# A change to a kernel

A Trainium2 kernel in raw Bass. Each change is traced through the code before it is run; then its result is given, and at the end why.

## The inputs

From the reference program:

~~~python
D_MODEL = 1024
BATCH = 1
SEQ = 256
DEPTH = 4
CHUNK = 64
QBLOCK = 128
ROPE_THETA = 10000.0
EPS = 1e-6
N_MIXERS = 3
N_A = (DEPTH + 2) // 3
N_B = (DEPTH + 1) // 3
N_C = DEPTH // 3
A_WIDTH = D_MODEL
CONV_WIDTH = 3
B_HEADS = 16
B_HEAD_DIM = 64
B_WIDTH = B_HEADS * B_HEAD_DIM
IDX_HEADS = 8
IDX_DIM = 64
IDX_ROPE_DIM = 32
TOPK_MAX = 256
B_IN_COLS = 4 * B_WIDTH + IDX_HEADS * IDX_DIM + IDX_DIM + IDX_HEADS
C_HEADS = 16
C_Q_LORA = 384
C_KV_LORA = 256
C_NOPE = 64
C_ROPE = 32
C_V = 64
C_QK = C_NOPE + C_ROPE
C_WIDTH = C_HEADS * C_V
C_IN_COLS = C_Q_LORA + C_KV_LORA + C_ROPE + C_WIDTH
DEPTH_2 = 2
N_MIXERS_2 = 2
EXPAND = 2
D_INNER = EXPAND * D_MODEL
POOL_WINDOWS = (2, 4, 8, 16)
N_POOL_GROUPS = len(POOL_WINDOWS)
POOL_GROUP_DIM = D_INNER // N_POOL_GROUPS
SB_HEADS = 16
SB_QK_DIM = 64
SB_V_DIM = D_INNER // SB_HEADS
SB_QK_WIDTH = SB_HEADS * SB_QK_DIM
Q_BLOCK = 128
RMS_EPS = 1e-6
N_POOL_LAYERS = (DEPTH_2 + 1) // 2
N_SB_LAYERS = DEPTH_2 // 2
def setup_inputs(seed=0):
    out = dict(first_inputs(seed))
    for name, value in second_inputs(seed + 1).items():
        if name != "x":
            out[name + "_2"] = value
    return out
def setup_inputs(seed=0):
    import zlib
    import numpy as np
    out = dict(_drawn_inputs(seed))
    spreads = {}
    factors = {'b_norm': 2.781,
     'b_q_norm': 8.0,
     'b_k_norm': 8.0,
     'c_norm': 8.0,
     'c_q_lat_norm': 8.0,
     'c_kv_lat_norm': 8.0,
     'c_q_norm': 8.0,
     'c_k_norm': 8.0,
     'norm_g_2': 4.042,
     'pool_scale_2': 7.192,
     'norm_f_2': 2.712}
    for name, (base, spread) in spreads.items():
        noise = np.random.default_rng([zlib.crc32(name.encode()), seed]).standard_normal(out[name].shape)
        drawn = base * np.exp(spread * noise) if base else spread * noise
        out[name] = __import__('jax').numpy.asarray(drawn.astype(out[name].dtype))
    for name, factor in factors.items():
        out[name] = (out[name] * factor).astype(out[name].dtype)
    return out
~~~

## The kernel

This version passes the check below. Parts that the changes do not touch are left out, as marked.

~~~python
from contextlib import ExitStack
import numpy as np
import concourse.bass as bass
from concourse import mybir
F32 = mybir.dt.float32
F32R = mybir.dt.float32r
I32 = mybir.dt.int32
ACT = mybir.ActivationFunctionType
ALU = mybir.AluOpType
ds = bass.ds
P = 128
D = 1024
T = 256
NK = D // P
# ... lines 15 to 26 left out
A0, B0, C0, A1, P0, S0, END = 0, 10, 22, 32, 42, 58, 74
# ... lines 28 to 59 left out
def build(nc, a, out):
    ctx = ExitStack()
    with ctx:
# ... lines 63 to 75 left out
        xh, xl = put("xh", [P, NK, T], F32R), put("xl", [P, NK, T], F32R)
# ... lines 77 to 81 left out
        arena = put("arena", [P, 48, T])
# ... lines 83 to 94 left out
        vB = at("vB", [P, NT, 1024], F32, arena_at + 16 * tile_bytes)
        vC = at("vC", [P, NT, 1024], F32, arena_at + 32 * tile_bytes)
# ... lines 97 to 148 left out
        acc = ctx.enter_context(nc.psum_tensor("acc", [P, 4, 512], F32))
# ... lines 150 to 186 left out
        def k_square(e):
            return arena[:, 44 + e % 4, :]
# ... lines 189 to 192 left out
        def turned_out(i):
            if i % 2 and i < 8:
                return "turn_out_v", i // 2 + 1
            return "turn_out_a", i // 2 + 1 if i < 9 else i - 3
        def turn_out(i):
            t = 16 + 2 * i if i < 8 else 2 * (i - 8)
            return arena[0:96, t:t + 2, :], (G_CK if i < 8 else G_CQ)
# ... lines 200 to 207 left out
        def stick_bank(half, t):
            return aux[:, t, :] if half else stick_banks(0)[t]
# ... lines 210 to 219 left out
        for i, (kind, g) in enumerate(POOL_UNITS):
            if kind == "mix":
                shapes[P0 + i] = (4, 512)
        for first in (A0 + 8, B0 + 10, C0 + 8, A1 + 8):
            shapes[first] = shapes[first + 1] = (4, 1024)
        for first in (P0 + 12, S0 + 12):
            for u in range(first, first + 4):
                shapes[u] = (4, 1024)
        def unit_shape(u):
            return shapes.get(u, (8, 512))
# ... lines 230 to 241 stand in the diff
                        for q in range(4) for i, n in (((first + q) // 2, (first + q) % 2),)}
        STICK_VALUES = {2: 0, 9: 3, 11: 4}
        STICK_TAKES = {4: 1, 7: 2, 14: 5}
        STICK_SILUS = {6: 1, 8: 2, 15: 3}
        def free_slot(eng, u):
            eng.wait_ge(lo_ready, 2 * u - 2)
        @block.sync
        def _(sp):
            def load(u, pieces):
# ... lines 251 to 254 left out
            def slot(u, k, c):
# ... lines 256 to 258 left out
            def plain(u, w, k0, c0):
# ... lines 260 to 264 left out
                load(u, [(slot(u, k, c)[:, ka:ka + kn, ca:ca + cn], rows(w, k0 + ka, kn, c0 + ca, cn))
                         for ka, kn, ca, cn in cuts])
            def conv_layer(u0, j):
# ... lines 268 to 276 left out
                def step(b, f, guard):
                    dst = slot(b, 8, 512)
# ... lines 279 to 283 left out
                if u0 == 0:
# ... lines 285 to 290 left out
                    step(1, 3, 4)
                else:
                    for b in range(2):
                        step(b, b, 2 * (u0 + b) - 2)
                with sp.Fori(2 if u0 == 0 else 1, 4) as i:
                    for b in range(2):
                        step(b, i * 2 + b, i * 4 + 2 * (u0 + b) - 2)
# ... lines 298 to 301 left out
            for half in range(2):
                c = slice(512 * half, 512 * half + 512)
                for t in range(NT):
                    sp.dma_start(xrow[:, t, c], a["x"][0, t * P:(t + 1) * P, c]).then_inc(sem(f"x_in{half}"), 16)
            conv_layer(A0, 0)
            w = a["b_w_in"][0]
            for n, c in enumerate((4096, 4608, 0, 1024, 512, 1536, 2048, 3072, 2560, 3584)):
# ... lines 309 to 323 left out
            for i, (kind, j) in enumerate(POOL_UNITS):
# ... lines 325 to 330 left out
            for n, c in enumerate((0, 2, 1, 3, 8, 4, 5, 9, 10, 6, 7, 11)):
# ... lines 332 to 342 left out
        def _(act):
# ... lines 344 to 372 left out
            def split_quarter(u, q):
                if q == 0:
                    act.wait_ge(landed[u % 2], 64 * (u // 2))
                    act.wait_ge(unit_done, u - 1)
                c = half_cut(u)[1] // 4
                ins = A(whi[u % 2][:, c * q:c * q + c], raw[u % 2][:, c * q:c * q + c], ACT.Copy)
                if q % 2:
                    ins.then_inc(hi_ready, 1)
                elif u == C0 + 7 and q == 0:
                    ins.then_inc(sem("quarter_hi"), 1)
            def split(u, part=(0, 1)):
                cut, end = half_cut(u)
                if 0 in part:
# ... lines 386 to 389 left out
                if 1 in part:
                    split_half(u % 2, cut, end)
            def renorm(m, gain):
                if gain is not None:
                    for n in range(NK):
                        act.wait_ge(sem("x_ready"), 4 * m + n // 2 + 1)
                        A(xh[:, n, :], xT[:, n, :], ACT.Copy, scale=G[:, gain + n:gain + n + 1])\
# ... lines 397 to 399 left out
                for n in range(2):
                    act.wait_ge(sem("x_ready"), 4 * m + 2 * n + 2)
                    A(arena[:, 4 * n:4 * n + 4, :], xT[:, 4 * n:4 * n + 4, :], ACT.Square)\
# ... lines 403 to 414 left out
            def conv_layer(u0, m):
                cgS, zr, sz, yA = (arena[:, n, :] for n in (10, 12, 14, 17))
                def step(b, i, j, u):
# ... lines 418 to 425 left out
                    act.wait_ge(sem("y_ready"), y0 + j + 1)
                    A(yh[:, ds(j, 1), :], yA, ACT.Copy).then_inc(sem("yh_ready"), 1)
                y0 = y_count[0]
                ky = 0 if m == 0 else 8
                for b in range(2):
                    step(b, 0, b, u0 + b)
                with act.Fori(1, 4) as i:
                    for b in range(2):
                        step(b, i, i * 2 + b, i * 2 + (u0 + b))
# ... lines 435 to 472 left out
            def token_out(e):
                for j in (2 * e, 2 * e + 1):
                    act.wait_ge(sem("turned"), j + 1)
                    t0, t = TOKEN_TILES[e], j % 2
                    A(arena[:, t0:t0 + 4, t * P:t * P + P], turned_bank(j).rearrange("p (n t) -> p n t", n=4), ACT.Copy)\
# ... lines 478 to 494 left out
            A(arena[:, 36, :], aux[:, 0, 0:T], ACT.Copy).then_inc(sem("ki_out"), 1)
# ... lines 496 to 526 left out
            def values(v, u, n, s):
                act.wait_ge(unit_done, u + 1)
                for t in range(NT):
                    A(v[:, t, 512 * n:512 * n + 512], acc[:, 2 * s + t, :], ACT.Copy,
                      scale=rT[:, 4 + t:5 + t]).then_inc(sem("v_ready"), 1)
            values(vB, B0 + 6, 0, 0)
            split(B0 + 8, (1,))
            token_out(4)
            def silu(t, n, count):
                act.wait_ge(sem("z_raw"), count)
                A(arena[:, t:t + n, :], arena[:, t:t + n, :], ACT.Silu).then_inc(sem("z_ready"), 1)
            tanhs = [0]
            def half_tanh(t, count):
                act.wait_ge(sem("z_raw"), count)
                if tanhs[0]:
                    act.wait_ge(sem("z_half"), tanhs[0])
                tanhs[0] += 1
                A(tz[:, :, :], arena[:, t:t + 2, :], ACT.Tanh).then_inc(sem("tanh_ready"), 1)
            def softmax_heads(layer):
# ... lines 546 to 554 stand in the diff
                            act.wait_ge(sem("logits"), h0 + i + 1)
                            A(L[:, 0:P], L[:, 0:P], ACT.Exp, bias=st[:, 0:1], scale=nf[:, i:i + 1], accum_out=st[:, 2:3])\
                                .then_inc(sem("exp_ready"), 1)
                            A(L[:, P:W384], L[:, P:W384], ACT.Exp, bias=st[:, 1:2],
                              scale=nf[:, HEADS + i:HEADS + i + 1], accum_out=st[:, 3:4]).then_inc(sem("exp_ready"), 1)
# ... lines 560 to 568 stand in the diff
                            if h >= 2:
                                act.wait_ge(sem("pv_done"), h0 + h - 1)
                            A(work[:, 2 + h % 2, :], aux[:, 2 + h % 2, 0:W384], ACT.Copy)\
# ... lines 572 to 582 stand in the diff
            split(C0)
            renorm(2, G_C)
            split(C0 + 1)
            def latent_square(t, bank, lo, hi, n):
                A(lat_scrap[:, t, n, 0:hi - lo], acc[:, bank, lo:hi], ACT.Square, accum_out=lss[:, 2 * n + t:2 * n + t + 1])\
                    .then_inc(sem("lat_sq"), 1)
            def turn_copy(i):
                act.wait_ge(sem("head_turned"), i + 1)
                dst, gain = turn_out(i)
                A(dst, heads96(turn_bank(i)), ACT.Copy, scale=G[0:96, gain:gain + 1]).then_inc(sem("turn_out_a"), 1)
# ... lines 593 to 616 left out
            for i, n in enumerate((3, 4, 0, 1, 2)):
# ... lines 618 to 622 left out
            for c in range(4):
# ... lines 624 to 628 left out
                A(vC[:, 0, 256 * c:256 * c + 256].rearrange("p (h d) -> p h d", d=64), src[:, :, 64:128], ACT.Copy)\
# ... lines 630 to 665 left out
            split_quarter(C0 + 7, 0)
            turn_copy(10)
            split_quarter(C0 + 7, 1)
# ... lines 669 to 683 left out
            for i, (kind, g) in enumerate(POOL_UNITS):
                if kind == "x":
                    split(P0 + i + 2)
                elif kind == "z":
# ... lines 688 to 690 left out
                    act.wait_ge(sem("z_raw"), 4 + g + 1)
                    A(arena[:, 39:43, :], arena[:, 39:43, :], ACT.Silu).then_inc(sem("z_ready"), 1)
                else:
# ... lines 694 to 698 left out
                    y_high(y_count[0], dst, arena[:, 39:43, :])
# ... lines 700 to 713 left out
            values(vS, S0 + 5, 0, 1)
            nc.scalar.preload_act_table_set("natural_log_exp_and_others")
            A(sums_r[:, :], cst[:, C_ONE:C_TRI + P], ACT.Copy).then_inc(sem("sums_ready"), 1)
            def stick_split(slot):
                if slot in STICK_SPLITS:
                    split_quarter(*STICK_SPLITS[slot])
            def stick_value(f):
                n = FILLERS[f][1]
                act.wait_ge(unit_done, S0 + 7 + f)
                for t in range(NT):
                    A(vS[:, t, 512 * n:512 * n + 512], stick_banks(f)[t], ACT.Copy, scale=rT[:, 4 + t:5 + t])\
                        .then_inc(sem("v_ready"), 1)
# ... lines 726 to 755 left out
            def final_square(t, half):
                n = 2 * t + half
                act.wait_ge(sem("out_psum"), n + 1)
                A(final_scrap[:, t, HALVES[half]], stick_bank(half, t), ACT.Square, accum_out=lss[:, n:n + 1])\
# ... lines 760 to 780 left out
        def _(dve):
# ... lines 782 to 795 left out
            def split_quarter(u, q):
                if u == C0 + 7 and q == 0:
                    dve.wait_ge(sem("quarter_hi"), 2)
                elif q % 2 == 0 or (u == C0 + 7 and q == 1):
                    dve.wait_ge(hi_ready, 2 * u + 1 + q // 2)
                c = half_cut(u)[1] // 4
                c = slice(c * q, c * q + c)
                ins = TT(wlo[u % 2][:, c], raw[u % 2][:, c], whi[u % 2][:, c].bitcast(F32), ALU.subtract)
                if q % 2:
                    ins.then_inc(lo_ready, 1)
                elif u == C0 + 7 and q == 0:
                    ins.then_inc(sem("quarter_lo"), 1)
            def split(u, part=(0, 1)):
                cut, end = half_cut(u)
                if 0 in part:
                    dve.wait_ge(hi_ready, 2 * u + 1)
                    split_half(u % 2, 0, cut)
                if 1 in part:
                    dve.wait_ge(hi_ready, 2 * u + 2)
                    split_half(u % 2, cut, end)
            def renorm(m, gain):
                for c in range(5):
# ... lines 818 to 831 left out
                    if c and gain is not None:
                        dve.wait_ge(sem("x_ready"), 4 * m + c)
                        for n in (2 * c - 2, 2 * c - 1):
                            dve.wait_ge(sem("xh_ready"), 8 * m + n + 1)
                            STT(xl[:, n, :], xT[:, n, :], G[:, gain + n:gain + n + 1], xh[:, n, :].bitcast(F32),
# ... lines 837 to 839 left out
            def token_squares(m):
                dve.wait_ge(sem("sq_ready"), 2 * m + 2)
                me.link(TT(arena[:, 0:4, :], arena[:, 0:4, :], arena[:, 4:8, :], ALU.add))
                me.link(TT(arena[:, 0:2, :], arena[:, 0:2, :], arena[:, 2:4, :], ALU.add))
                TT(arena[:, 0, :], arena[:, 0, :], arena[:, 1, :], ALU.add).then_inc(sem("sq_sum"), 1)
# ... lines 845 to 866 left out
            def take(u, t, name, scale=None, s=None, space=acc):
                dve.wait_ge(unit_done, u + 1)
                for c in range(2):
                    src, dst = two(space[:, 2 * (u % 2 if s is None else s) + c, :]), arena[:, t + 2 * c:t + 2 * c + 2, :]
                    if scale is None:
                        ins = TT(dst, src, rb, ALU.mult)
                    else:
                        ins = STT(dst, src, scale, rb, ALU.mult, ALU.mult)
                ins.then_inc(sem(name), 1)
# ... lines 876 to 886 left out
            def conv_layer(u0, j2, k):
                cgS, u0t, zr, bgr, sz, c1, g, yA = (arena[:, n, :] for n in (10, 11, 12, 13, 14, 15, 16, 17))
# ... lines 889 to 891 left out
                def step(b, j, u):
# ... lines 893 to 908 left out
                for b in range(2):
                    step(b, b, u0 + b)
                with dve.Fori(1, 4) as i:
                    me.enter(i, 1, 6)
                    for b in range(2):
                        step(b, i * 2 + b, i * 2 + (u0 + b))
# ... lines 915 to 984 left out
            def index_head(h):
                dve.wait_ge(sem("idx_relu"), h + 1)
                for t, (lo, hi) in enumerate(((0, P), (P, W384))):
# ... lines 988 to 1043 left out
            split_quarter(B0 + 8, 2)
            take(B0 + 7, 24, "z_raw", 0.5)
            split_quarter(B0 + 8, 3)
            dve.wait_ge(sem("picked"), 2)
            halves = [0]
            def half_silu(t):
                halves[0] += 1
                dve.wait_ge(sem("tanh_ready"), halves[0])
                STT(arena[:, t:t + 2, :], tz[:, :, :], 1.0, arena[:, t:t + 2, :], ALU.add, ALU.mult)\
                    .then_inc(sem("z_half"), 1)
            def gate(t, z0, o, n, gates):
                dve.wait_ge(sem("pv_done"), n)
                dve.wait_ge(sem("z_half"), gates)
                dve.wait_ge(sem("yl_ready"), gate_n[0])
                TT(ytmp[:, :], o, arena[:, z0 + t, :], ALU.mult).then_inc(sem("y_ready"), 1)
                gate_n[0] += 1
# ... lines 1060 to 1066 stand in the diff
                    if i >= 4:
                        dve.wait_ge(sem("pt_psum"), h0 + i - 3)
                    for n, (lo, hi) in enumerate(((0, P), (P, W384))):
                        ins = V.tensor_tensor_reduce(L[:, lo:hi], S[:, lo:hi], bias[:, lo:hi], -1.0, 3.0e38,
                                                     ALU.add, ALU.min, st[:, n:n + 1])
                    me.link(ins)
                    by = fqB.rearrange("p (t h) -> p h t", t=NT)[:, i, :]
                    TT(st[:, 0:2], st[:, 0:2], by, ALU.mult).then_inc(sem("logits"), 1)
                def division(h):
                    dve.wait_ge(sem("exp_ready"), 2 * (h0 + h) + 2)
                    L, st = logit_buf(h)
                    me.link(V.reciprocal(st[:, 2:4], st[:, 2:4]))
                    for n, (lo, hi) in enumerate(((0, P), (P, W384))):
                        ins = TS(L[:, lo:hi], L[:, lo:hi], st[:, 2 + n:3 + n], None, ALU.mult)
                    ins.then_inc(sem("p_ready"), 1)
                for j in range(HEADS // 2 + 2):
# ... lines 1083 to 1107 stand in the diff
            split(C0 + 1)
            def turn_copy(i):
                dve.wait_ge(sem("head_turned"), i + 1)
                dst, gain = turn_out(i)
                TS(dst, heads96(turn_bank(i)), G[0:96, gain:gain + 1], None, ALU.mult).then_inc(sem("turn_out_v"), 1)
            def latent_low(n):
                gain = G_KVL + n - 3 if n >= 3 else G_QL + n
                STT(yl[:, n, :], aux_tile(n - 3) if n >= 3 else acc_tile(1, n), G[:, gain:gain + 1],
                    yh[:, n, :].bitcast(F32), ALU.mult, ALU.subtract).then_inc(sem("latl_ready"), 1)
            split(C0 + 2, (0,))
# ... lines 1118 to 1144 left out
            take(C0 + 2, 40, "z_raw", 0.5, s=1, space=aux)
# ... lines 1146 to 1160 left out
            for c in range(4):
# ... lines 1162 to 1166 left out
                V.tensor_copy(vC[:, 1, 256 * c:256 * c + 256].rearrange("p (h d) -> p h d", d=64), src[:, :, 64:128])\
# ... lines 1168 to 1215 left out
            TT(q, q, qturn_v[:, :, :], ALU.add).then_inc(sem("q_done_v"), 1)
            split_quarter(C0 + 7, 0)
            q_factor(0)
            split_quarter(C0 + 7, 1)
# ... lines 1220 to 1234 left out
            def pool_y_low(g):
# ... lines 1236 to 1238 left out
                TT(lo[:, rows, :], arena[:, 39:43, :], hi[:, rows, :].bitcast(F32), ALU.subtract)\
                    .then_inc(sem("yl_ready"), 1)
            for i, (kind, g) in enumerate(POOL_UNITS):
# ... lines 1242 to 1250 left out
                elif kind == "z":
# ... lines 1252 to 1255 left out
                    for c in range(2):
                        ins = TT(arena[:, 39 + 2 * c:41 + 2 * c, :], psum[c], rb, ALU.mult)
                    ins.then_inc(sem("z_raw"), 1)
                else:
                    dve.wait_ge(sem("z_ready"), g + 1)
                    for n in range(4):
                        c = G_PS + 4 * ORDER[g] + n
                        ins = STT(arena[:, 39 + n, :], acc_tile(i % 2, n), G[:, c:c + 1], arena[:, 39 + n, :],
# ... lines 1264 to 1274 left out
            take(S0, 0, "sb_raw", 0.125)
            split(S0 + 2)
            take(S0 + 1, 8, "sb_raw")
            split(S0 + 3)
            take(S0 + 2, 4, "sb_raw", 0.125)
            split(S0 + 4)
            take(S0 + 3, 12, "sb_raw")
            split(S0 + 5)
            take(S0 + 4, 32, "z_raw")
            split(S0 + 6)
            dve.wait_ge(sem("stick_in"), 16)
            def stick_take(f):
                dve.wait_ge(unit_done, S0 + 7 + f)
                t = 32 + 4 * FILLERS[f][1]
                for c in range(2):
                    ins = TT(arena[:, t + 2 * c:t + 2 * c + 2, :], two(stick_banks(f)[c]), rb, ALU.mult)
                ins.then_inc(sem("z_raw"), 1)
            def stick_split(slot):
                if slot in STICK_SPLITS:
                    split_quarter(*STICK_SPLITS[slot])
            def stick_gate(h):
# ... lines 1296 to 1299 left out
                TT(ytmp[:, :], acc[:, 0, c:c + T], arena[:, 32 + h, :], ALU.mult).then_inc(sem("y_ready"), 1)
# ... lines 1301 to 1334 left out
            def weighted(t, half):
                dve.wait_ge(sem("final_sq"), 2 * t + half + 1)
                TT(yrow[:, t, HALVES[half]], stick_bank(half, t), gain_f[:, HALVES[half]], ALU.mult)\
                    .then_inc(sem("weighted"), 1)
            for t in range(NT):
                part, ms, f, scratch = lss[:, 4 + t:5 + t], rT[:, t:t + 1], rT[:, 4 + t:5 + t], rT[:, 6 + t:7 + t]
                dve.wait_ge(sem("final_sq"), 2 * t + 1)
                me.link(TS(part, lss[:, 2 * t:2 * t + 1], 1.0 / D, EPS, ALU.mult, ALU.add))
                weighted(t, 0)
                dve.wait_ge(sem("final_sq"), 2 * t + 2)
                STT(ms, lss[:, 2 * t + 1:2 * t + 2], 1.0 / D, part, ALU.mult, ALU.add).then_inc(sem("ms_ready"), 1)
# ... lines 1346 to 1353 left out
        def _(pool):
# ... lines 1355 to 1360 left out
            for n, name in enumerate(("b_q_norm", "b_k_norm")):
                pool.dma_start(gain_b[:, n, :], a[name].broadcast_to([P, 64])).then_inc(sem("gain_in"), 16)
            for n, name in enumerate(("c_q_norm", "c_k_norm")):
# ... lines 1364 to 1370 left out
            def conv_layer(k):
                cgS, u0t, zr, bgr, sz, c1, g, yA = (arena[:, n, :] for n in (10, 11, 12, 13, 14, 15, 16, 17))
# ... lines 1373 to 1377 left out
                y0 = yl_n[0]
                with pool.Fori(0, 8) as j:
# ... lines 1380 to 1384 left out
                    pool.wait_ge(sem("yh_ready"), j + (y0 + 1))
# ... lines 1386 to 1391 left out
            def angles(ang, k_, part_, turned):
                for s, quarter in ((0, 0.25), (1, 0.0)):
                    w_ = turned(s)
                    me.link(TS(k_, ang, float(1 / (2 * np.pi)), quarter, ALU.mult, ALU.add))
# ... lines 1396 to 1398 left out
                    for part in TWO_PI:
                        me.link(TS(part_, k_, -part, None, ALU.mult))
                        me.link(TT(w_, src, part_, ALU.add))
                        src = w_
                    if quarter:
                        me.link(TS(w_, w_, float(np.pi / 2), None, ALU.add))
                    TS(w_, w_, -PI_SAFE, PI_SAFE, ALU.max, ALU.min).then_inc(sem("angle_ready"), 1)
            def token_squares(m):
                pool.wait_ge(sem("sq_ready"), 2 * m + 2)
                me.link(TT(arena[:, 0:4, :], arena[:, 0:4, :], arena[:, 4:8, :], ALU.add))
                me.link(TT(arena[:, 0:2, :], arena[:, 0:2, :], arena[:, 2:4, :], ALU.add))
                TT(arena[:, 0, :], arena[:, 0, :], arena[:, 1, :], ALU.add).then_inc(sem("sq_sum"), 1)
# ... lines 1411 to 1421 left out
            for n in range(2):
                for half in range(2):
                    c, other = slice(32 * half, 32 * half + 32), slice(32 - 32 * half, 64 - 32 * half)
                    TT(qk_tab[:, n, 0, :, c], cosB, by_token(gain_b[:, n, c]), ALU.mult).then_inc(sem("tab_ready"), 1)
                    TT(qk_tab[:, n, 1, :, c], sinB, by_token(gain_b[:, n + 2 * (half == 0), other]), ALU.mult)\
                        .then_inc(sem("tab_ready"), 1)
            for half in range(2):
                c = slice(16 * half, 16 * half + 16)
                nc.gpsimd.tensor_copy(idx_tab[:, 0, :, c], cosI).then_inc(sem("tab_ready"), 1)
                TS(idx_tab[:, 1, :, c], sinI, 1.0 if half else -1.0, None, ALU.mult).then_inc(sem("tab_ready"), 1)
# ... lines 1432 to 1435 left out
            for n in range(2):
                for half in range(2):
                    c, other = slice(16 * half, 16 * half + 16), slice(16 - 16 * half, 32 - 16 * half)
                    TT(c_tab[:, n, 0, :, c], cosI, by_token(gain_c[:, n, c]), ALU.mult)
                    ins = TT(c_tab[:, n, 1, :, c], sinI, by_token(gain_c[:, n + 2 * (half == 0), other]), ALU.mult)
# ... lines 1441 to 1486 left out
            for g in range(2):
                for t in range(NT - g):
# ... lines 1489 to 1494 left out
                    TT(q, q, qturn[:, :, :], ALU.add).then_inc(sem("q_done"), 1)
                    pool.wait_ge(sem("q_done"), 2 * g + t + 1)
# ... lines 1497 to 1530 left out
        def _(pe):
# ... lines 1532 to 1540 left out
            def unit(u, tiles, h, l, before=None, k0=0, first=True, part=None):
                K, C = unit_shape(u)
                wh, wl = w_view(u, K, C)
                ka, kn = part or (0, K)
                for k in range(ka, ka + kn):
                    if u < 2 and k % 4 == 0:
                        pe.wait_ge(sem("first_lo"), 2 * u + k // 4 + 1)
                    if u < 2 and k % 4 == 2:
                        pe.wait_ge(lo_ready, 2 * u + k // 4 + 1)
                    if u == C0 + 7 and k in (0, 2):
                        pe.wait_ge(lo_ready if k else sem("quarter_lo"), 2 * u + 1 if k else 2)
                    elif u >= 2 and k == 0:
                        pe.wait_ge(lo_ready, 2 * u + 1)
                    if u >= 2 and k == (K + 1) // 2:
                        pe.wait_ge(lo_ready, 2 * u + 2)
                    if before:
                        before(k)
                    for n, (o, c, m) in enumerate(tiles):
                        ins = three(o, wh[:, k, c:c + m], wl[:, k, c:c + m], h[:, k0 + k, :], l[:, k0 + k, :],
                                    first and k == 0 and n % 2 == 0)
                if ka + kn == K:
                    ins.then_inc(unit_done, 1)
            def in_tiles(s):
                return [(acc_tile(s, n), P * n, P) for n in range(4)]
# ... lines 1565 to 1571 left out
            def square_sums(m):
                if m < 6:
                    pe.wait_ge(sem("sq_sum"), m + 1)
                for n in range(1 if m < 6 else NK):
# ... lines 1576 to 1579 left out
                    for t in range(NT):
                        ins = mm(aux[:, 0, t:t + 1], arena[:, n, t * P:t * P + P], ones[:, 0:1],
# ... lines 1582 to 1595 left out
            def out_unit(u, k0, h, l, wait, first):
                unit(u, [(aux_tile(n), P * n, P) for n in range(NK)], h, l, wait, k0=k0, first=first)
# ... lines 1598 to 1632 left out
            def out_pair(u, y0):
                out_unit(u, 0, yh, yl, lambda kt: pe.wait_ge(sem("yl_ready"), y0 + kt + 1), True)
                last_out_unit(u + 1, 4, yh, yl, lambda: pe.wait_ge(sem("yl_ready"), y0 + 8))
            def conv_layer(u0, m, k, y0):
                unit(u0, in_tiles(0), xh, xl, x_wait(m))
                unit(u0 + 1, in_tiles(1), xh, xl, spread_late(m))
                whv, wlv = zip(*(w_view(b, 8, 512) for b in range(2)))
                with pe.Fori(1, 4) as i:
                    for b in range(2):
                        pe.wait_ge(sem("acc_free"), i * 2 + (8 * k + b - 1))
                        for kt in range(8):
                            if kt in (0, 4):
                                pe.wait_ge(lo_ready, i * 4 + (2 * (u0 + b) + 1 + kt // 4))
                            for n in range(4):
                                ins = three(acc_tile(b, n), whv[b][:, kt, P * n:P * n + P],
                                            wlv[b][:, kt, P * n:P * n + P], xh[:, kt, :], xl[:, kt, :],
                                            kt == 0 and n % 2 == 0)
                        ins.then_inc(unit_done, 1)
                out_pair(u0 + 8, y0)
            conv_layer(A0, 0, 0, 0)
            def token_unit(u, before=None, part=(0, 8)):
                k_, c_ = unit_shape(u)
                wh, wl = w_view(u, k_, c_)
                for k in range(part[0], part[0] + part[1]):
# ... lines 1657 to 1662 left out
                    for t in range(NT):
                        tok = slice(t * P, t * P + P)
                        ins = three(acc[:, 2 * (u % 2) + t, 0:c_], xh[:, k, tok], xl[:, k, tok], wh[:, k, :],
                                    wl[:, k, :], k == 0)
                if sum(part) == 8:
# ... lines 1668 to 1684 left out
            unit(B0 + 1, [(acc[0:72, 2, 0:T], 0, 72)], xh, xl)
            def taken(name, count):
                pe.wait_ge(sem(name), count)
# ... lines 1688 to 1702 left out
            def index_scores(h):
# ... lines 1704 to 1710 left out
                mm(o[:, 0:P], arena[rows, t, 0:P], arena[rows, 36, 0:P], True)
                mm(o[:, P:W384], arena[rows, t, P:T], arena[rows, 36, :], True).then_inc(sem("idx_s"), 1)
# ... lines 1713 to 1740 left out
            unit(B0 + 7, in_tiles(1), xh, xl, turn_at({6: 4}))
            def v_unit(u, s, k0=0, kn=8):
                wh, wl = w_view(u, 8, 512)
                for k in range(k0, k0 + kn):
                    if k in (0, 4):
                        pe.wait_ge(lo_ready, 2 * u + 1 + k // 4)
                    for t in range(NT):
                        tok = slice(t * P, t * P + P)
                        ins = three(acc[:, 2 * s + t, :], xh[:, k, tok], xl[:, k, tok], wh[:, k, :],
# ... lines 1750 to 1775 stand in the diff
                    pe.wait_ge(lo_ready, 2 * u + 1 + k // 2)
                pe.wait_ge(sem("yl_ready"), y0 + k + 1)
                for n in range(4):
                    c = slice(512 * half + P * n, 512 * half + P * n + P)
                    ins = three(attention_tile(4 * half + n), wh[:, k, c], wl[:, k, c], yh[:, k, :], yl[:, k, :],
                                k == 0 and n % 2 == 0)
                if k == 3 and half == 1:
# ... lines 1783 to 1797 stand in the diff
                elif i >= 14:
                    taken(*turned_out(i - 2))
                g = i % 8 // 4
                o, src = turn_bank(i), (kfull if i < 8 else qraw)[2 * g:2 * g + 2]
                for n in range(2):
# ... lines 1803 to 1809 stand in the diff
                        if j:
                            pe.wait_ge(sem("logits"), h0 + 2 * j)
                        if layer == 1:
                            taken(*turned_out(max(8 + j, 9)))
                        for i in (2 * j, 2 * j + 1):
# ... lines 1815 to 1820 stand in the diff
                        if t:
                            pe.wait_ge(sem("y_ready"), 8 + 8 * layer + t)
                        if layer == 0 and t in (0, 4):
                            taken("v_ready", 2 + t // 2)
                        if layer == 1 and t == 0:
                            taken(*turned_out(15))
                        for n, (c, p) in enumerate(((0, slice(0, T)), (P, slice(T, W384)))):
                            for h in (2 * t, 2 * t + 1):
                                o = acc[64 * (h % 2):64 * (h % 2) + 64, 0, T * (t % 2):T * (t % 2) + T]
# ... lines 1830 to 1836 stand in the diff
                        for h in (2 * j - 2, 2 * j - 1):
                            pe.wait_ge(sem("p_ready"), h0 + h + 1)
                            if h >= 2:
                                pe.wait_ge(sem("pt_ready"), h0 + h - 1)
                            for n in range(3):
# ... lines 1842 to 1851 stand in the diff
                for n in range(NK):
                    c = slice(P * n, P * n + P)
                    for k in range(4):
                        ins = three(attention_tile(n), wh[:, k, c], wl[:, k, c], yh[:, 4 + k, :], yl[:, 4 + k, :], False)
                    if n % 2 and n < NK - 1:
                        ins.then_inc(sem("out_bank"), 1)
                ins.then_inc(unit_done, 1)
# ... lines 1859 to 1865 stand in the diff
                    square_sums(2)
            def latent_turns(k):
                if k == 2:
                    spread(2)
                if k == 6:
                    taken("lat_a", 1)
                    taken("lat_v", 1)
                    for n in (3, 4, 0, 1, 2):
                        for t in range(NT):
# ... lines 1875 to 1880 left out
            unit(C0 + 2, [(aux_tile(4 + n), P * n, P) for n in range(4)], xh, xl, latent_turns)
# ... lines 1882 to 1891 left out
            for e in range(8):
                if e == 2:
                    taken("z_raw", 3)
# ... lines 1895 to 1899 left out
            for e in range(8):
# ... lines 1901 to 1905 left out
                ins = latent_event(8 + e, u, 0, 3, c, W384)
                ins.then_inc(sem(q_signal(e)[0]), 1)
                if e == 5:
                    taken("k_done", 2)
                    for i in range(4):
                        turn_heads(i)
            taken("k_done", 4)
            for i in range(4, 8):
                turn_heads(i)
# ... lines 1915 to 1926 stand in the diff
                x_wait(4)(k)
                if k == 5:
                    square_sums(4)
                if k == 7:
                    spread(4)
            for i, (kind, g) in enumerate(POOL_UNITS):
                if i >= 2:
                    kind2, g2 = POOL_UNITS[i - 2]
                    taken(*{"x": ("xb_taken", 2 * g2 + 2), "z": ("z_raw", 4 + g2 + 1),
# ... lines 1936 to 1938 left out
                unit(P0 + i, in_tiles(i % 2), *((ph, pl) if kind == "mix" else (xh, xl)),
# ... lines 1940 to 1945 left out
            unit(S0, in_tiles(0), xh, xl, x_wait(5))
            unit(S0 + 1, in_tiles(1), xh, xl, spread_late(5))
            taken("sb_raw", 1)
            unit(S0 + 2, in_tiles(0), xh, xl)
            taken("sb_raw", 2)
            unit(S0 + 3, in_tiles(1), xh, xl)
            taken("sb_raw", 3)
            unit(S0 + 4, in_tiles(0), xh, xl)
            taken("sb_raw", 4)
            v_unit(S0 + 5, 1)
            q, k = pair(0), pair(8)
            def stick_seed(half):
                pe.wait_ge(sem("x_ready"), 24)
                for t in range(NT):
                    for n in range(4):
                        nc.tensor.matmul(stick_bank(half, t)[:, P * n:P * n + P], xT[:, 4 * half + n, t * P:t * P + P], ident,
                                         is_transpose=True, start=n == 0, stop=False, skip_group_check=True)
            def stick_out(u, kt, half, tiles=range(NT)):
                wh, wl = w_view(u, 4, 1024)
                if half == 0 and kt % 2 == 0:
# ... lines 1966 to 1969 left out
                if h == 0:
                    stick_seed(half)
                for t in tiles:
                    tok = slice(t * P, t * P + P)
                    ins = three(stick_bank(half, t), hi[:, tok], lo[:, tok], wh[:, kt, HALVES[half]], wl[:, kt, HALVES[half]],
                                False)
                if kt == 3 and half == 1 and u < S0 + 15:
# ... lines 1977 to 1998 left out
            def stick_values(*heads):
                if heads[0]:
                    pe.wait_ge(sem("y_ready"), 36 + heads[0])
                else:
                    taken("z_raw", 9)
                for n, h in enumerate(heads):
                    pe.wait_ge(sem("a_ready"), h + 1)
                    pe.wait_ge(sem("v_ready"), 4 + 2 * (h // 4 + 1))
# ... lines 2007 to 2010 left out
            FREED = (("z_raw", 9), ("v_ready", 6), ("v_ready", 8), ("z_raw", 10), ("z_raw", 11), ("v_ready", 10))
            def stick_piece(p):
                f, kt = p // 8, p % 8
                if f >= 6:
                    if p == 48:
                        taken("v_ready", 12)
# ... lines 2017 to 2024 left out
                for n in range(NT if FILLERS[f][0] == "v" else 4):
                    if FILLERS[f][0] == "v":
                        tok = slice(n * P, n * P + P)
                        ins = three(bank[n], xh[:, kt, tok], xl[:, kt, tok], wh[:, kt, :], wl[:, kt, :], kt == 0)
                    else:
                        c = slice(P * n, P * n + P)
                        ins = three(bank[n // 2][:, n % 2 * T:n % 2 * T + T], wh[:, kt, c], wl[:, kt, c], xh[:, kt, :],
                                    xl[:, kt, :], kt == 0 and n % 2 == 0)
# ... lines 2033 to 2060 left out
            for kt in range(4):
                for half in range(2):
                    stick_out(S0 + 14, kt, half)
            pe.wait_ge(sem("y_ready"), 52)
            for t in range(NT):
                for half in range(2):
                    for kt in range(4):
                        stick_out(S0 + 15, kt, half, (t,))
# ... lines 2069 to 2089 left out
~~~

## The check

Each version is built for the chip and then run in the instruction-level simulator with its race detector on. The run must end, and the outputs must be finite and agree with the reference within bounds. A version can fail by a data race, a semaphore race, a deadlock, NaN or inf, wrong values, a read of memory that it has not written, or a refusal by the build. The simulator fills memory that was never written with NaN and refuses most reads of bytes that still belong to an earlier tile.

## Change 1, to the kernel above

~~~diff
--- before.py
+++ after.py
@@ -230,12 +230,25 @@
         def half_cut(u):
             k, c = unit_shape(u)
             return (k + 1) // 2 * c, k * c
-        def quarters(u, halves):
-            return {step: tuple((u, 2 * half + n) for n in range(2)) for half, step in enumerate(halves)}
-        SPARSE_SPLITS = {**quarters(B0 + 9, (0, 1)), **quarters(B0 + 10, (2, 3)), **quarters(B0 + 11, (5, 8))}
-        MLA_SPLITS = {0: ((C0 + 7, 2), (C0 + 7, 3)), **quarters(C0 + 8, (2, 3)), **quarters(C0 + 9, (5, 8))}
-        SPARSE_TANH = {0: (24,), 1: (26,), 4: (28,), 5: (30,)}
-        MLA_TANH = {1: (40,), 2: (42,), 4: (44,), 5: (46,)}
+        def by_slot(*placed):
+            table = {}
+            for slots, what in placed:
+                for n, s in enumerate(slots):
+                    table.setdefault(s, []).append(what(n))
+            return table
+        def quarter(u, q0=0):
+            return lambda n: (u, q0 + n)
+        HIGHS = (by_slot(((0, 0, 1, 1), quarter(B0 + 9)), ((4, 9, 11, 13), quarter(B0 + 10)), ((17, 17, 23, 23), quarter(B0 + 11))),
+                 by_slot(((0, 3), quarter(C0 + 7, 2)), ((3, 8, 9, 11), quarter(C0 + 8)), ((12, 15, 25, 26), quarter(C0 + 9))))
+        TANHS = (by_slot(((0, 3, 17, 21), lambda n: 24 + 2 * n)), by_slot(((3, 5, 18, 21), lambda n: 40 + 2 * n)))
+        LOWS = (by_slot(((0, 0, 1, 4), quarter(B0 + 9)), ((8, 13, 16, 20), quarter(B0 + 10)), ((31, 32, 36, 36), quarter(B0 + 11))),
+                by_slot(((0, 4), quarter(C0 + 7, 2)), ((9, 13, 15, 20), quarter(C0 + 8)), ((32, 34, 35, 38), quarter(C0 + 9))))
+        HALF_SILUS = (by_slot(((4, 8, 24, 28), lambda n: 24 + 2 * n)), by_slot(((4, 8, 24, 28), lambda n: 40 + 2 * n)))
+        Z_TAKES = (21, 16)
+        V_PIECES = (by_slot(((0, 0, 0, 0, 3, 3, 3, 3), int)), {})
+        TURNS = ({}, by_slot(((0, 0, 4, 4), lambda n: 12 + n)))
+        Z_PIECES = (by_slot(((6, 6, 6, 9, 12, 12, 15, 15), int)), by_slot(((1, 2, 4, 4, 6, 9, 12, 12), int)))
+        OUT_PIECES = (by_slot(((19, 19, 19, 23, 23, 26, 28, 28), int)), by_slot(((15, 15, 19, 23, 23, 26, 29, 29), int)))
         FILLERS = (("v", 1), ("z", 1), ("z", 2), ("v", 2), ("v", 3), ("z", 3))
         FILLS = (3, 4, 3, 4, 3, 4, 3, 4, 3, 4, 3, 3, 3, 3, 3, 4)
         STICK_SPLITS = {2 * i + n: (S0 + 7 + j, q) for j, first in enumerate((0, 5, 9, 14, 19, 23, 28))
@@ -546,9 +559,15 @@
                 h0 = HEADS * layer
                 y_count[0] += 8
                 nc.scalar.preload_act_table_set("exp_and_others")
+                def beside(slot):
+                    if layer == 0 and slot == 3:
+                        values(vB, B0 + 8, 1, 1)
+                    for u, q in HIGHS[layer].get(slot, ()):
+                        split_quarter(u, q)
+                    for t in TANHS[layer].get(slot, ()):
+                        half_tanh(t, 2 * layer + 1 + (t >= (44 if layer else 28)))
                 for j in range(HEADS // 2 + 1):
-                    if layer == 0 and j == 2:
-                        values(vB, B0 + 8, 1, 1)
+                    beside(3 * j)
                     for i in (2 * j, 2 * j + 1):
                         if i < HEADS:
                             L, st = logit_buf(i)
@@ -560,9 +579,7 @@
                     if layer == 1 and j < 2:
                         turn_copy(12 + 2 * j)
                         turn_copy(13 + 2 * j)
-                    if j == 8:
-                        for u, q in (SPARSE_SPLITS, MLA_SPLITS)[layer][j]:
-                            split_quarter(u, q)
+                    beside(3 * j + 1)
                     if j:
                         for h in (2 * j - 2, 2 * j - 1):
                             act.wait_ge(sem("pt_psum"), h0 + h + 1)
@@ -572,11 +589,7 @@
                                 .then_inc(sem("pt_ready"), 1)
                     if j >= 2:
                         y_high(8 + 8 * layer + j - 1, yh[:, j - 2, :], ytmp[:, :])
-                    if j < 8:
-                        for u, q in (SPARSE_SPLITS, MLA_SPLITS)[layer].get(j, ()):
-                            split_quarter(u, q)
-                    for t in (SPARSE_TANH, MLA_TANH)[layer].get(j, ()):
-                        half_tanh(t, 2 * layer + 1 + (t >= (44 if layer else 28)))
+                    beside(3 * j + 2)
                 y_high(16 + 8 * layer, yh[:, 7, :], ytmp[:, :])
             softmax_heads(0)
             nc.scalar.preload_act_table_set("natural_log_exp_and_others")
@@ -1060,7 +1073,13 @@
             gate_n = [8]
             def softmax_heads(layer, bias, z0):
                 h0 = HEADS * layer
-                splits = (SPARSE_SPLITS, MLA_SPLITS)[layer]
+                def beside(slot):
+                    for u, q in LOWS[layer].get(slot, ()):
+                        split_quarter(u, q)
+                    for t in HALF_SILUS[layer].get(slot, ()):
+                        half_silu(t)
+                    if slot == Z_TAKES[layer]:
+                        take((B0 + 9, C0 + 7)[layer], (28, 44)[layer], "z_raw", 0.5, s=1)
                 def minima(i):
                     (L, st), S = logit_buf(i), aux[:, i % 2, :]
                     dve.wait_ge(sem("s_psum"), h0 + i + 1)
@@ -1083,25 +1102,17 @@
                     if j < HEADS // 2:
                         minima(2 * j)
                         minima(2 * j + 1)
-                    for t in (SPARSE_TANH, MLA_TANH)[layer].get(j - 1, ()):
-                        half_silu(t)
-                    if j == 9:
-                        for u, q in splits[8]:
-                            split_quarter(u, q)
+                    beside(4 * j)
                     if j >= 2:
                         t = j - 2
                         gate(t, z0, acc[:, 0, T * (t % 2):T * (t % 2) + T], h0 + 2 * t + 2, 4 * layer + t // 2 + 1)
+                    beside(4 * j + 1)
                     for n in range(2):
-                        if layer == 0 and j == 4 and n:
-                            take(B0 + 9, 28, "z_raw", 0.5)
-                        if j - 1 in splits and j < 9:
-                            split_quarter(*splits[j - 1][n])
                         if j < HEADS // 2:
                             division(2 * j + n)
+                        beside(4 * j + 2 + n)
                     if layer == 1 and j == 0:
                         q_factor(1)
-                    if layer == 1 and j == 3:
-                        take(C0 + 7, 44, "z_raw", 0.5)
             softmax_heads(0, pick, 24)
             split(C0)
             renorm(2, G_C)
@@ -1750,26 +1761,23 @@
                                     wl[:, k, :], k == 0)
                 if k0 + kn == 8:
                     ins.then_inc(unit_done, 1)
-            def sparse_filler(f):
-                if f < 4:
-                    if f == 0:
+            def beside_heads(layer, slot):
+                for i in TURNS[layer].get(slot, ()):
+                    turn_heads(i)
+                for k in V_PIECES[layer].get(slot, ()):
+                    if k == 0:
                         taken("z_raw", 1)
-                    v_unit(B0 + 8, 1, 2 * f, 2)
-                if 5 <= f < 9:
-                    if f == 5:
-                        taken("v_ready", 4)
-                    unit(B0 + 9, in_tiles(1), xh, xl, part=(2 * (f - 5), 2))
-                out_filler(f, 0)
-            def out_filler(f, layer):
-                u, y0, at = (C0 + 8, 16, (9, 11, 12, 13)) if layer else (B0 + 10, 8, (10, 11, 12, 13))
-                if f == at[0]:
-                    taken("z_raw", 2 * layer + 2)
-                if f in at:
-                    attention_out(u, y0, at.index(f), 0)
-                if 15 <= f < 17:
-                    if f == 15:
+                    v_unit(B0 + 8, 1, k, 1)
+                for k in Z_PIECES[layer].get(slot, ()):
+                    if k == 0:
+                        taken(*(turned_out(11) if layer else ("v_ready", 4)))
+                    unit((B0 + 9, C0 + 7)[layer], in_tiles(1), xh, xl, part=(k, 1))
+                for n in OUT_PIECES[layer].get(slot, ()):
+                    if n == 0:
+                        taken("z_raw", 2 * layer + 2)
+                    if n == 4:
                         taken("logits", HEADS * layer + HEADS)
-                    attention_out(u, y0, f - 15, 1)
+                    attention_out((B0 + 10, C0 + 8)[layer], 8 + 8 * layer, n % 4, n // 4)
             def attention_out(u, y0, k, half):
                 wh, wl = w_view(u, 4, 1024)
                 if k % 2 == 0:
@@ -1783,15 +1791,6 @@
                     ins.then_inc(unit_done, 1)
             def attention_tile(n):
                 return acc_tile(1, n) if n < 4 else aux_tile(n - 4)
-            def mla_filler(f):
-                if f in (0, 2):
-                    turn_heads(12 + f)
-                    turn_heads(13 + f)
-                if f in (1, 3, 5, 6):
-                    if f == 1:
-                        taken(*turned_out(11))
-                    unit(C0 + 7, in_tiles(1), xh, xl, part=(2 * (1, 3, 5, 6).index(f), 2))
-                out_filler(f, 1)
             def turn_heads(i):
                 if 4 <= i < 12:
                     taken(*turned_out(i - 4))
@@ -1803,7 +1802,7 @@
                     for t in range(NT):
                         ins = nc.tensor.transpose(o[0:96, T * n + t * P:T * n + t * P + P], src[t][:, 2 * (i % 4) + n, :], ident)
                 ins.then_inc(sem("head_turned"), 1)
-            def paired_heads(layer, q, k, v, filler):
+            def paired_heads(layer, q, k, v):
                 h0 = HEADS * layer
                 for j in range(HEADS // 2 + 2):
                     if j < HEADS // 2:
@@ -1815,6 +1814,7 @@
                             mm(aux[:, i % 2, 0:P], q(i)[:, 0:P], k(i)[:, 0:P], True)
                         for i in (2 * j, 2 * j + 1):
                             mm(aux[:, i % 2, P:W384], q(i)[:, P:T], k(i), True).then_inc(sem("s_psum"), 1)
+                    beside_heads(layer, 3 * j)
                     if j >= 2:
                         t = j - 2
                         pe.wait_ge(sem("pt_ready"), h0 + 2 * t + 2)
@@ -1830,7 +1830,7 @@
                                 ins = mm(o[:, c:T], v[:, n, 64 * h:64 * h + 64], work[:, 2 + h % 2, p], n == 0)
                                 if n:
                                     ins.then_inc(sem("pv_done"), 1)
-                    filler(2 * j)
+                    beside_heads(layer, 3 * j + 1)
                     if layer == 0 and j == 1:
                         taken("tok_out", 10)
                     if 1 <= j <= HEADS // 2:
@@ -1842,10 +1842,8 @@
                                 ins = nc.tensor.transpose(aux[:, 2 + h % 2, n * P:n * P + P],
                                                           logit_buf(h)[0][:, n * P:n * P + P], ident)
                             ins.then_inc(sem("pt_psum"), 1)
-                    filler(2 * j + 1)
+                    beside_heads(layer, 3 * j + 2)
             def attention_last_out(u, y0):
-                for k in range(2, 4):
-                    attention_out(u, y0, k, 1)
                 wh, wl = w_view(u + 1, 4, 1024)
                 pe.wait_ge(lo_ready, 2 * u + 4)
                 pe.wait_ge(sem("yl_ready"), y0 + 8)
@@ -1859,7 +1857,7 @@
             def pair(t0):
                 return lambda h: arena[64 * (h % 2):64 * (h % 2) + 64, t0 + h // 2, :]
             taken("tok_out", 6)
-            paired_heads(0, pair(0), pair(8), vB, sparse_filler)
+            paired_heads(0, pair(0), pair(8), vB)
             attention_last_out(B0 + 10, 8)
             def sums_late(k):
                 if k == 4:
@@ -1915,12 +1913,7 @@
             taken("q_done", 2)
             for i in range(8, 12):
                 turn_heads(i)
-            def mla_heads_filler(f):
-                if f == 0:
-                    taken("q_done", 3)
-                    taken("q_done_v", 1)
-                mla_filler(f)
-            paired_heads(1, lambda h: arena[0:96, h, :], lambda h: arena[0:96, 16 + h, :], vC, mla_heads_filler)
+            paired_heads(1, lambda h: arena[0:96, h, :], lambda h: arena[0:96, 16 + h, :], vC)
             attention_last_out(C0 + 8, 16)
             conv_layer(A1, 3, 1, 24)
             def pool_first(k):
~~~

### Trace

1. Hunks in order.
   - Tables: the `quarters`, `SPARSE_*` and `MLA_*` tables become slot tables `HIGHS, TANHS, LOWS, HALF_SILUS, Z_TAKES, V_PIECES, TURNS, Z_PIECES, OUT_PIECES`.
   - ScalarE: `beside(3*j..3*j+2)` places `values(vB, B0 + 8, 1, 1)`, high quarters (`whi`, `hi_ready`) and tanhs (`tz`, `tanh_ready`).
   - VectorE: `beside(4*j..4*j+3)` places low quarters (`wlo`, `lo_ready`), half silus (`z_half`) and the z take (acc banks 2 and 3, `z_raw`).
   - TensorE: `sparse_filler`, `out_filler` and `mla_filler` become `beside_heads`. `attention_last_out` loses its k = 2, 3 calls.
   - `mla_heads_filler` disappears with its two waits.

2. `by_slot` by hand: `((0, 0, 4, 4), lambda n: 12 + n)` gives {0: [12, 13], 4: [14, 15]}. `Z_PIECES[1]` is {1: [0], 2: [1], 4: [2, 3], 6: [4], 9: [5], 12: [6, 7]}, all eight k in order. `OUT_PIECES[0]` is {19: [0, 1, 2], 23: [3, 4], 26: [5], 28: [6, 7]}; `n % 4, n // 4` gives four k for half 0, then four for half 1. That replaces the two calls removed from `attention_last_out`.

3. Is any new placement circular? Layer 0, first trips: TensorE runs V pieces 0–3 at slot 0 and 4–7 at slot 3 (j = 1, after `logits` 2). ScalarE's `values` at its slot 3 waits for that unit, and TensorE waits `v_ready` 4 only at slot 6. ScalarE's second tanh (slot 3) waits `z_half` 1, which VectorE gives at slot 4, after minima 2 and 3. Those minima need `s_psum`, which TensorE issues at j = 1 before slot 3. No cycle there.

4. Layer 0, middle trip: the z unit ends at TensorE slot 15 (j = 5, after `logits` 10). VectorE takes it at slot 21 (j = 5). ScalarE's high quarter of B0+11 and tanh of tile 28 stand at slot 17 (j = 5), after exps 10 and 11. VectorE reaches slot 21 through gate t = 3, which needs `pv_done` 8 from TensorE's j = 5, fed by `pt_ready` 8 from ScalarE's j = 4. TensorE's out piece k = 2 at slot 19 (j = 6) is preceded by the low quarter at VectorE slot 20 (j = 5). These close.

5. Layer 0, end: gate t = 4 at j = 6 wants `z_half` 3, and `beside(24)` runs `half_silu(28)` just before it. Gate t = 6 at j = 8 wants 4, placed at slot 28 (j = 7). Out piece 4 at slot 23 (j = 7) waits `logits` 16 before using the aux tiles; the last score matmuls are already issued at j = 7, so VectorE can reach that count.

6. Layer 1, z unit: piece k = 0 waits `quarter_lo` 2, k = 2 waits `lo_ready` 2u+1 and k = 4 waits 2u+2. The last low quarter is at VectorE slot 4 (j = 1), against TensorE slot 6 (j = 2). The unit ends at slot 12 (j = 4), and VectorE takes it at slot 16 (j = 4) from `s=1`. ScalarE's tanh of tile 44 at slot 18 wants `z_raw` 4, which that take gives. `taken(*turned_out(11))`, `turn_out_a` 8, is kept at k = 0.

7. The removed block: before, `mla_heads_filler(0)` ran `taken("q_done", 3)` and `taken("q_done_v", 1)`, then `mla_filler(0)` called `turn_heads(12)` and `turn_heads(13)`. Now `beside_heads(1, 0)` calls them directly. Does anything else carry these waits? In `turn_heads(12)`, `if 4 <= i < 12` is false and `elif i >= 14` is false, so it waits on nothing. For 14, the wait is `turned_out(12)` = `turn_out_a` 9, a copy that follows the turn itself.

8. What do those turns read? `g = i % 8 // 4` is 4 // 4 = 1, and `src = qraw[2*g:2*g+2]`, so group 1 of the raw queries, both token tiles. GpSimd's loop `for g in range(2): for t in range(NT - g)` ends with `TT(q, q, qturn[:, :, :], ALU.add).then_inc(sem("q_done"), 1)`: counts 1 and 2 are group 0, count 3 is group 1, t = 0. The remaining tile is VectorE's `TT(q, q, qturn_v[:, :, :], ALU.add).then_inc(sem("q_done_v"), 1)`. The removed counts are exactly the completions of group 1.

9. Could an earlier TensorE wait cover it? The last is `taken("q_done", 2)`, which GpSimd raises before starting group 1, t = 0. Then come turns 8–11 on group 0. Inside `paired_heads` at j = 0, `taken(*turned_out(max(8 + j, 9)))` is `turned_out(9)` = ("turn_out_a", 6), the ScalarE copy of head turn 9, gated by `head_turned` 10. That copy depends on TensorE's own group 0 turn. The score matmuls at j = 0 have no `logits` wait, and slot 0 follows immediately.

10. Could the weight split order VectorE's part? The low quarter of C0+7 comes after the `q_done_v` add, and TensorE waits `quarter_lo` at piece k = 0. That piece is at slot 1, after turns 12 and 13 at slot 0, and it would not cover GpSimd's tile anyway. Some ScalarE lines before copy 9 are left out; no printed line ties them to `q_done` 3 or `q_done_v` 1.

11. So TensorE's transposes read `qraw` group 1 while the in-place adds of GpSimd and VectorE may be running or not yet issued. The Trainium skill's architecture page says engines run in parallel and synchronise only through semaphores, and calls unsynced concurrent access to the same memory a hazard. The rotary sum could also be missed, giving wrong scores, but the unordered read and write come first.

12. Weighing: the slot tables traced without a cycle and the unit pieces are complete. The loss of the two waits is unconditional in layer 1 at slot 0, on every schedule. The forecast is a data race on the raw query tile between the transposes of turns 12 and 13 and the final query adds; wrong values would follow only if the race went unreported.

Verdict before the run: it fails with a data race (chance of passing: 4 in 100).

### Result

The version deadlocked.

~~~text
DeadlockException: Deadlock detected!
simulate(): machine quiescent with 44 timeline(s) still parked — deadlock:
  core 0 I-2478: parked on SemWait { wait: SyncWait { sync_type: semaphore, id: 102, ant_name: Some("hi_ready"), wait_mode: sem_ge_imm, wait_value: Some(41), wait_reg: None }, receive_overhead_ns: 7 }
  core 0 I-300: parked on SemWait { wait: SyncWait { sync_type: semaphore, id: 103, ant_name: Some("lo_ready"), wait_mode: sem_ge_imm, wait_value: Some(42), wait_reg: None }, receive_overhead_ns: 0 }
  core 0 I-4079: parked on SemWait { wait: SyncWait { sync_type: semaphore, id: 137, ant_name: Some("yh_ready"), wait_mode: sem_ge_imm, wait_value: Some(9), wait_reg: None }, receive_overhead_ns: 35 }
[cut]
~~~

## Trying a fix

`hi_ready` 41 is 2u+1 for u = B0+10 = 20: VectorE's low quarter 0, placed by `LOWS[0]` at slot 8. ScalarE raises it only with quarter 1, at its slot 9. Before that, its j = 2 `y_high` needs `y_ready` 9 from gate t = 0, which VectorE runs after `beside(8)`. That closes a circle. `yh_ready` 9 is that `y_high`'s missing signal; `lo_ready` 42 is likely the load of unit 22. The message is cut.

The low quarter must follow the gate. Slot 9 does this and leaves ScalarE's table alone; layer 1 already pairs low slot 9 with high slot 8.

Steps 7 to 9 name a separate slip: turn 12 lost `q_done` 3 and `q_done_v` 1. Both return before it.

~~~diff
--- before.py
+++ after.py
@@ -242,5 +242,5 @@
                  by_slot(((0, 3), quarter(C0 + 7, 2)), ((3, 8, 9, 11), quarter(C0 + 8)), ((12, 15, 25, 26), quarter(C0 + 9))))
         TANHS = (by_slot(((0, 3, 17, 21), lambda n: 24 + 2 * n)), by_slot(((3, 5, 18, 21), lambda n: 40 + 2 * n)))
-        LOWS = (by_slot(((0, 0, 1, 4), quarter(B0 + 9)), ((8, 13, 16, 20), quarter(B0 + 10)), ((31, 32, 36, 36), quarter(B0 + 11))),
+        LOWS = (by_slot(((0, 0, 1, 4), quarter(B0 + 9)), ((9, 13, 16, 20), quarter(B0 + 10)), ((31, 32, 36, 36), quarter(B0 + 11))),
                 by_slot(((0, 4), quarter(C0 + 7, 2)), ((9, 13, 15, 20), quarter(C0 + 8)), ((32, 34, 35, 38), quarter(C0 + 9))))
         HALF_SILUS = (by_slot(((4, 8, 24, 28), lambda n: 24 + 2 * n)), by_slot(((4, 8, 24, 28), lambda n: 40 + 2 * n)))
@@ -1764,4 +1764,7 @@
             def beside_heads(layer, slot):
                 for i in TURNS[layer].get(slot, ()):
+                    if i == 12:
+                        taken("q_done", 3)
+                        taken("q_done_v", 1)
                     turn_heads(i)
                 for k in V_PIECES[layer].get(slot, ()):
~~~

At slot 9 gate t = 0 has already raised `y_ready` 9, so ScalarE finishes j = 2 and raises `hi_ready` 41. The next need, `hi_ready` 42 at slot 16, is met by ScalarE slot 13 after exps 8 and 9. The restored waits stand at j = 0 before turn 12, as before the change. Recounting both layers' tables shows no other circle. The remaining risk is a bank or tile conflict resting on left-out lines, so passing is likely. Chance of passing: 86 in 100.

The patched version passed the check.

The run confirms that slot 9 breaks the circle and that the repaired tables of both layers finish; the patched version was not run on a chip. The patch cures the fault and gives up only the low quarter's place ahead of gate 0. By the printed lines ScalarE's quarter 1 at slot 7 would cure it too (not run), so "The low quarter must follow the gate" is too strict. No run had slot 9 without the restored waits, so their need is not proven. That `y_high` waits for `y_ready` 9 and raises `yh_ready` 9 rests on its left-out body; the parked `yh_ready` 9 and the passing run agree with it.

## Why change 1 failed

The deciding rule is the code's wait order: an engine's later signal cannot free an earlier wait on the same engine. The skill's PSUM page calls the ScalarE and VectorE queues strict FIFO.

Before the change, `quarters(B0 + 10, (2, 3))` put the first pair on ScalarE at j = 2, and VectorE split it one trip later, after its gate. A chip would hang too (not run).

The trace in hindsight. Step 4 went wrong. The trips that it names are right, but its "VectorE reaches slot 21" does not hold, since VectorE stops at slot 8. It begins its middle trip at j = 4 to 6 and ends "These close", so B0+10's first pair was never set side by side: `quarter(B0 + 10)` at (4, 9, 11, 13) in `HIGHS` against (8, 13, 16, 20) in `LOWS`. Step 3 stopped at VectorE slot 4. Dividing 8 by 4 and 9 by 3 gives VectorE j = 2 and ScalarE j = 3.

Step 12's "traced without a cycle" is therefore false, and its forecast of a data race in layer 1 failed, since the run stopped in layer 0.

The lost `q_done` 3 and `q_done_v` 1 waits of steps 7 to 11 are a finding on the printed lines only. The patched version passed with them restored; no run reached those turns without them, so the race is neither shown nor ruled out.

To carry over. When work is re-slotted on two engines by tables, convert each producer and consumer slot to its trip and position for every unit, and list the waits the producer's engine must pass first. A consumer's wait placed ahead of a signal that one of those waits needs, directly or through another engine, closes a cycle.
